# A change to a kernel

A Trainium2 kernel in raw Bass. Each change is traced through the code before it is run; then its result is given, and at the end why.

## The inputs

From the reference program:

~~~python
D_MODEL = 1024
BATCH = 1
SEQ = 2048
DEPTH = 1
D_MIX = D_MODEL
HG_HEADS = 4
HG_DK = 64
HG_DV = 64
HG_WIDTH = HG_HEADS * HG_DV
HG_CHUNK = 64
POOL_WINDOWS = (2, 4, 8, 16)
POOL_GROUPS = len(POOL_WINDOWS)
POOL_GDIM = 64
POOL_WIDTH = POOL_GROUPS * POOL_GDIM
ATT_HEADS = 8
ATT_KV_HEADS = 2
ATT_HDIM = 64
ATT_WIDTH = ATT_HEADS * ATT_HDIM
WINDOW = 128
ATT_BLOCK = WINDOW
D_FF = 2816
CONV_WIDTH = 3
EPS = 1e-6
IN_COLS = (HG_HEADS * HG_DK, HG_HEADS * HG_DK, HG_WIDTH, HG_WIDTH, POOL_WIDTH,
           ATT_WIDTH, ATT_KV_HEADS * ATT_HDIM, ATT_KV_HEADS * ATT_HDIM)
IN_SPLITS = tuple(int(s) for s in np.cumsum(IN_COLS)[:-1])
D_IN = sum(IN_COLS)
kernel_name = 'hymba_style_hybrid_block'
_drawn_inputs = setup_inputs
def setup_inputs(seed: int = 0) -> dict:
    key = jax.random.key(seed)
    ks = jax.random.split(key, 20)
    def nrm(k, shape, scale):
        return jax.random.normal(k, shape, jnp.float32) * scale
    return {
        'x': nrm(ks[0], (BATCH, SEQ, D_MODEL), 1.0),
        'c': nrm(ks[1], (BATCH, D_MODEL), 1.0),
        'w_ada': nrm(ks[2], (DEPTH, D_MODEL, 6 * D_MODEL), D_MODEL ** -0.5),
        'b_ada': nrm(ks[3], (DEPTH, 6 * D_MODEL), 0.01),
        'g_pre_mix': 1.0 + nrm(ks[4], (DEPTH, D_MODEL), 0.1),
        'g_post_mix': 1.0 + nrm(ks[5], (DEPTH, D_MODEL), 0.1),
        'w_in': nrm(ks[6], (DEPTH, D_MODEL, D_IN), D_MODEL ** -0.5),
        'hg_lb_logits': nrm(ks[7], (DEPTH, HG_HEADS * HG_DK), 1.0),
        'hg_norm': 1.0 + nrm(ks[8], (DEPTH, HG_DV), 0.1),
        'pool_w': nrm(ks[9], (DEPTH, POOL_GROUPS, POOL_GDIM, POOL_GDIM), POOL_GDIM ** -0.5),
        'pool_scale': 1.0 + nrm(ks[10], (DEPTH, POOL_WIDTH), 0.1),
        'attn_sinks': nrm(ks[11], (DEPTH, ATT_HEADS), 1.0),
        'w_out': nrm(ks[12], (DEPTH, D_MIX, D_MODEL), D_MIX ** -0.5),
        'g_pre_ffn': 1.0 + nrm(ks[13], (DEPTH, D_MODEL), 0.1),
        'g_post_ffn': 1.0 + nrm(ks[14], (DEPTH, D_MODEL), 0.1),
        'w_up': nrm(ks[15], (DEPTH, D_MODEL, 2 * D_FF), D_MODEL ** -0.5),
        'conv_w': nrm(ks[16], (DEPTH, CONV_WIDTH, 2 * D_FF), CONV_WIDTH ** -0.5),
        'conv_b': nrm(ks[17], (DEPTH, 2 * D_FF), 0.01),
        'w_down': nrm(ks[18], (DEPTH, D_FF, D_MODEL), D_FF ** -0.5),
    }
def setup_inputs(seed=0):
    import zlib
    import numpy as np
    out = dict(_drawn_inputs(seed))
    spreads = {}
    factors = {'b_ada': 3.644, 'attn_sinks': 8.0, 'conv_b': 8.0}
    for name, (base, spread) in spreads.items():
        noise = np.random.default_rng([zlib.crc32(name.encode()), seed]).standard_normal(out[name].shape)
        drawn = base * np.exp(spread * noise) if base else spread * noise
        out[name] = jnp.asarray(drawn.astype(out[name].dtype))
    for name, factor in factors.items():
        out[name] = (out[name] * factor).astype(out[name].dtype)
    return out
~~~

## The kernel

This version passes the check below. Parts that the changes do not touch are left out, as marked.

~~~python
import concourse.bass as bass
from concourse import mybir
from contextlib import ExitStack
P = 128
D = 1024
S = 2048
BT = 512
NB = S // BT
TT = BT // P
KD = D // P
DIN = 2048
FF = 2816
# ... lines 13 to 30 left out
OFF_UP = tuple(U_IN + U_OUT + sum(U_UP[:f]) + KD * f for f in range(3))
OFF_DN = tuple(OFF_UP[f] + U_UP[f] for f in range(3))
UNITS = OFF_DN[2] + KD
# ... lines 34 to 37 left out
E_UP = (E_IN, E_DN0 + 2 * TT, E_DN0 + 2 * TT + U_UP[1])
EVACS = E_UP[2] + U_UP[2]
G_BANKS = (4, 7, 4, 7)
ADA_SETS = 6 * D // 512
ADA_PRE = 4
ADA_AFTER = {1: 4, 2: 5, 3: 6, 5: 7, 7: 8, 8: 9, 9: 10, 10: 11}
ADA_SLOT = ((0, 1), (2, 3), (4, 5), (6, 7), (0, 1), (2, 3), (8, 0), (1, 3), (8, 0), (1, 3), (7, 9), (0, 1))
ADA_BANK = 3
ADA_FIRST = (0, 2, 1, 3)
FILL_BANK = 7
FILL = {0: (13, 4, 8), 1: (14, 0, 2), 2: (14, 2, 5), 3: (14, 5, 8), 4: (15, 0, 2), 5: (15, 2, 4), 6: (15, 4, 6), 7: (15, 6, 8)}
# ... lines 49 to 55 stand in the diff
            ks, pair = kts[u % 4], kts[u % 4] + kts[u % 4 ^ 1]
            return False, (min(ks) - min(pair)) * 512, len(ks) * 512
    return True, (u % 2) * P, P
class Steps:
    def __init__(self, eng, sem, base=0):
        self.eng, self.sem, self.base, self.n = eng, sem, base, 0
    def __call__(self, ins):
        self.n += 1
        ins.then_inc(self.sem, 1)
        self.eng.wait_ge(self.sem, self.base + self.n)
def hymba_block(nc, x, c, w_ada, b_ada, g_pre_mix, g_post_mix, w_in, hg_norm, pool_w, pool_scale,
# ... lines 67 to 82 left out
    with ctx:
# ... lines 84 to 87 left out
        hTh = sb("hTh", [P, KD, BT], f32r)
        hTl = sb("hTl", [P, KD, BT], f32r)
        wt = sb("wt", [P, RING, 2, UK, P], f32r)
        wh, wl = wt[:, :, 0, :, :], wt[:, :, 1, :, :]
# ... lines 92 to 95 left out
        XT = sb("XT", [P, TT, D])
        T32 = sb("T32", [P, 2, BT])
        G = sb("G", [P, 2, D])
        ident = sb("ident", [P, P])
# ... lines 100 to 107 left out
        AB = sb("AB", [P, 2, 2, KD])
        GC = sb("GC", [P, 2, KD])
        cact = sb("cact", [P, KD])
        CA = sb("CA", [P, KD, 32])
# ... lines 112 to 124 left out
        rs = sb("rs", [P, 4, TT])
# ... lines 126 to 135 left out
        XN = sb("XN", [P, TT, D], fp32, nrm)
# ... lines 137 to 202 left out
        AWO = sb("AWO", [P, 4, 512], fp32, gk)
        gk.close()
        quarter = lambda y: y.rearrange("p (k n) -> p k n", n=512)
        AW = (quarter(XT[:, 0:2, :].rearrange("p t d -> p (t d)")), quarter(XT[:, 2:4, :].rearrange("p t d -> p (t d)")),
              AWA[:], AQ[:], quarter(ZB[:].rearrange("p a n -> p (a n)")),
              AWZ[:], AWQK[:], AWT[:], AWG[:], AWO[:])
        DG = AWT[:].rearrange("p k (a n) -> p (k a) n", n=P)
        RB = lambda e: G[:, e % 4 // 2, (e % 2) * 512:(e % 2) * 512 + 512]
        ada_bank = lambda e: ADA_FIRST.index(e) if e < ADA_PRE else ADA_BANK
        ada_turn = lambda e: ADA_FIRST.index(e) if e < ADA_PRE else e
# ... lines 213 to 219 stand in the diff
          prod_ready ph_ready p_ready y_added act_steps dve_steps dve_up act_ada pool_steps pe_fence dve_fence
          kept0 kept1 kept2 kept3 pair0 pair1 pair2 pair3""".split()
        s = {n: sem(n) for n in names}
        def split_place(u):
            chan, start, n = place(u)
            q = (u // 2) % 2
            if chan:
                return raw[:, q, :, start:start + n], wh[:, u % RING, :, :], wl[:, u % RING, :, :]
            return (raw[:, q, :, :].rearrange("p k n -> p (k n)")[:, start:start + n],
                    *(w[:, u % RING, :, :].rearrange("p k n -> p (k n)")[:, 0:n] for w in (wh, wl)))
        block = ctx.enter_context(nc.Block())
        @block.sync
        def _(sp):
# ... lines 233 to 252 left out
            sp.dma_start(XN[:], x_d[0:BT, :].rearrange("(t p) d -> p t d", p=P)).then_inc(s["next_loaded"], 16)
            load_set(2)
            load(0, w_in_d[:, :, IN_PAIRS[0] * P:IN_PAIRS[0] * P + 256], KD)
            load_set(1)
            load_set(3)
            load(1, w_in_d[:, :, IN_PAIRS[1] * P:IN_PAIRS[1] * P + 256], KD)
            sp.wait_ge(s["w_lo"], 2)
            load(0, w_in_d[:, :, IN_PAIRS[2] * P:IN_PAIRS[2] * P + 256], KD)
# ... lines 261 to 271 left out
            sp.sem_inc(s["out_stored"], 64)
# ... lines 273 to 288 left out
            def load_x(b):
                sp.wait_ge(s["pv_mm"], b * 8 + 8)
                sp.dma_start(XR[:], x_d[ds(b * BT, BT), :].rearrange("(t p) d -> p t d", p=P))\
                  .then_inc(s["x_loaded"], 16)
            def load_next(b):
                sp.wait_ge(s["prep_tr"], b * 16 + 16)
                sp.dma_start(XN[:], x_d[ds((b * BT + BT) % S, BT), :].rearrange("(t p) d -> p t d", p=P))\
                  .then_inc(s["next_loaded"], 16)
            def store_out(b, last=False):
                for t in range(TT - 1 if last else TT):
                    sp.wait_ge(s["fin_done"], b * 8 + TT + t + 1)
                    sp.dma_start(out_d[ds(b * BT + t * P, P), :], XT[:, t, :]).then_inc(s["out_stored"], 16)
                for h in range(2 if last else 0):
                    sp.wait_ge(s["fin_done"], b * 8 + 2 * TT + h)
                    half = slice(512 * h, 512 * h + 512)
                    sp.dma_start(out_d[ds(b * BT + 3 * P, P), half], XT[:, 3, half]).then_inc(s["out_stored"], 16)
            def first_block():
# ... lines 306 to 309 left out
                def load_pair(q, src):
                    free_raw(q)
                    load(q % 2, src, KD)
# ... lines 313 to 321 left out
                sp.wait_ge(s["prep_tr"], KD)
# ... lines 323 to 345 left out
                for f in range(3):
# ... lines 347 to 352 left out
                    for q in range(KD // 2):
# ... lines 354 to 359 left out
                for u in range(RING):
                    sp.wait_ge(s["unit_done"], UNITS + u - RING + 1)
                    fetch(u)
                store_out(0)
            def later_block(b, last):
                ub_ = b * UNITS
                def refill(u):
                    sp.wait_ge(s["unit_done"], ub_ + (u - RING + 1))
# ... lines 368 to 373 left out
                for f in range(3):
                    with sp.Fori(0, FH[f] // 2) as i:
                        for u in range(4):
                            sp.wait_ge(s["unit_done"], ub_ + i * 4 + (OFF_UP[f] + u - RING + 1))
# ... lines 378 to 380 left out
                    for u in range(KD):
                        refill(OFF_DN[f] + u)
                for u in range(0 if last else RING):
                    sp.wait_ge(s["unit_done"], ub_ + (UNITS + u - RING + 1))
# ... lines 385 to 390 left out
            sp.wait_ge(s["out_stored"], 64 * (NB + 1) + 16)
        @block.gpsimd
        def _(pool):
            step = Steps(pool, s["pool_steps"])
            step(pool.memset(ones[:], 1.0))
            step(pool.memset(ident[:], 0.0))
            step(pool.affine_select(out=ident[:], in_=ident[:], compare_op=ALU.not_equal, fill=1.0, base=0,
# ... lines 398 to 412 left out
            for q in range(2):
                step(pool.tensor_copy(eye[64 * q:64 * q + 64, :], ident[64 * q:64 * q + 64, 64 * q:64 * q + 64]))
# ... lines 415 to 442 left out
            for u in range(RING, OFF_UP[0]):
                pool.wait_ge(s["unit_done"], u - RING + 1)
                low(0, u)
            for f in range(3):
                with pool.Fori(0, FH[f] // 2) as i:
                    for u in range(4):
                        pool.wait_ge(s["unit_done"], i * 4 + (OFF_UP[f] + u - RING + 1))
                        low(i * 4, OFF_UP[f] + u)
                for u in range(KD):
                    pool.wait_ge(s["unit_done"], OFF_DN[f] + u - RING + 1)
                    low(0, OFF_DN[f] + u)
        @block.tensor
        def _(pe):
            mm, tr = nc.tensor.matmul, nc.tensor.transpose
# ... lines 457 to 461 left out
            tr(ps[:, 1, 0:91], stage[0:91, 0, :], ident[0:91, 0:91]).then_inc(s["stage_tr"], 1)
# ... lines 463 to 476 left out
            def prep_tiles(k):
                for t in range(TT):
                    ins = tr(ps[:, 4 + k % 4, t * P:t * P + P], XN[:, t, k * P:k * P + P], ident[:])
                ins.then_inc(s["prep_tr"], 1)
# ... lines 481 to 485 left out
            pe.wait_ge(s["xn_ready"], TT)
# ... lines 487 to 489 left out
            def gate_rows(i):
                pe.wait_ge(s["dg_ready"], i + 1)
                mm(ps[:, G_BANKS[i], :], ones[:], DG[:, 4 * i:4 * i + 4, :].rearrange("p a n -> p (a n)"),
                   start=True, stop=True).then_inc(s["g_mm"], 1)
            def one_block(b, first, last=False):
# ... lines 495 to 501 left out
                def k_tile(slot, k, bank):
                    w = wh[:, slot, k, :]
                    mm(ps[:, bank, :], w, hTh[:, k, :], start=(k == 0), stop=False)
                    mm(ps[:, bank, :], w, hTl[:, k, :], start=False, stop=False)
                    ins = mm(ps[:, bank, :], wl[:, slot, k, :], hTh[:, k, :], start=False, stop=(k == KD - 1))
                    if k == KD - 1:
                        ins.then_inc(s["unit_done"], 1)
# ... lines 509 to 514 left out
                def product_tm(u, n, ks, ph, parts, first, last, bank_free=None):
# ... lines 516 to 527 left out
                    ins.then_inc(s["unit_done"], 1)
                def k_tiles(u, k0, k1, halfway=None):
                    if k0 == 0:
                        weights(u)
                        if u > 12:
                            pe.wait_ge(s["acc_taken"], eb_ + u)
                        elif u == 12:
                            pe.wait_ge(s["level_taken"], b * 13 + 11)
                        elif first and u >= ADA_BANK:
                            pe.wait_ge(s["acc_taken"], u - ADA_BANK + 1)
                        elif not first and u >= RING:
                            pe.wait_ge(s["acc_taken"], eb_ + (u - RING + 1))
                    for k in range(k0, k1):
                        if u == 0:
                            pe.wait_ge(s["t32_split"], tb - 8 + k + 1)
# ... lines 543 to 552 left out
                def transposed(k, bank, tiles):
                    for t in tiles:
                        ins = tr(ps[:, bank, t * P:t * P + P], XN[:, t, k * P:k * P + P], ident[:])
                    return ins
                def token_major(xs, src, level=0):
                    if level:
                        pe.wait_ge(s["level_taken"], b * 13 + (2 * level + 1))
                    for x_, f in zip(xs, src):
                        pe.wait_ge(s["tok_taken"], b * 7 + (x_ - 1)) if x_ > 1 else None
                        for i in range(4):
                            ins = tr(ps[:, 6 + x_ % 2, i * P:i * P + P], f(i), ident[:])
# ... lines 564 to 566 left out
                def level(o, tok):
# ... lines 568 to 573 left out
                    else:
                        fenced(s["qk_ready"], b + 1)
                    for t in range(TT):
                        for j in range(2):
                            for c in range(2):
                                for par in range(2):
# ... lines 580 to 582 left out
                                    if o:
                                        col = (2 * t + j) * 32
                                        ins = mm(ps[to, 4 + 2 * (o % 2) + par, col:col + 32],
                                                 ZB[r, (o - 1) % 2, j * BT + tok0:j * BT + tok0 + 64],
                                                 ZR[r, (o - 1) % 2, j * TT + t, 32 * c:32 * c + 32], start=True, stop=True)
                                    else:
                                        col = 2 * t + j
                                        ins = mm(ps[to, 4 + par, col:col + 1], R[r, j, tok0:tok0 + 64], ones[r, 0:1],
                                                 start=True, stop=True)
                    ins.then_inc(s["level_mm"], 1)
                if first:
# ... lines 594 to 602 left out
                    for k in range(4, KD):
                        pe.wait_ge(s["t32_ready"], k - 3)
# ... lines 605 to 607 left out
                    for i in (1, 2):
                        tr(ps[:, ADA_BANK, 128 * i:128 * i + 88], stage[0:88, i, :], ident[0:88, 0:88]).then_inc(s["stage_tr"], 1)
                    for k in range(4, KD):
# ... lines 611 to 614 left out
                def scores(x_):
# ... lines 616 to 618 left out
                    for j in range(2):
                        for c in range(2):
                            for par in range(2):
                                r = slice(64 * par, 64 * par + 64)
                                tok0 = t * P + 64 * c
                                ins = mm(ps[64 * c:64 * c + 64, 2 * (x_ % 2) + par, j * 256:j * 256 + 192],
                                         AQ[r, 2 * hh + j, tok0:tok0 + 64], KT[r, hh, tok0:tok0 + 192], start=True, stop=True)
                    ins.then_inc(s["s_mm"], 1)
                def chunk_states():
                    fenced(s["level_taken"], b * 13 + 9)
                    for n in range(NC):
                        r = slice(64 * (n % 2), 64 * (n % 2) + 64)
                        for h in range(HH):
                            col = (n // 2) * P + (h // 2) * 64
                            ins = mm(ps[64 * (h % 2):64 * (h % 2) + 64, 4 + n % 2, col:col + 64],
# ... lines 634 to 636 left out
                def tokens_v():
                    pe.wait_ge(s["acc_taken"], eb_ + 6)
                    token_major((0, 1), [two_tiles(UT, 0, g) for g in range(2)])
                def tokens_va():
                    pe.wait_ge(s["acc_taken"], eb_ + 8)
# ... lines 642 to 645 left out
                def tokens_g():
                    pe.wait_ge(s["acc_taken"], eb_ + 10)
# ... lines 648 to 667 left out
                pe.wait_ge(s["acc_taken"], eb_ + 12)
# ... lines 669 to 675 left out
                k_tiles(12, 2, KD)
                def pooling():
                    fenced(s["pool_ready"], b + 1)
                    for a in range(2):
                        for q in range(2):
                            r = slice(64 * q, 64 * q + 64)
                            ins = mm(ps[r, 5 + a, :], PW[r, a, r], R[r, a, :], start=True, stop=True)
                    ins.then_inc(s["pool_mm"], 1)
                def recurrence():
                    place = lambda t, h: (4 + h % 2, slice(t * P + (h // 2) * 64, t * P + (h // 2) * 64 + 64))
                    for t in range(TT):
                        for h in range(HH):
                            bank, cols = place(t, h)
                            for c in range(2):
                                r = slice(64 * c, 64 * c + 64)
                                ins = mm(ps[r, bank, cols], A[r, t, h, :], VH[r, t, h * 64:h * 64 + 64],
# ... lines 692 to 696 left out
                    for t in range(TT):
                        for h in range(HH):
                            bank, cols = place(t, h)
                            r = slice(64 * (h % 2), 64 * (h % 2) + 64)
                            for par in range(2):
                                cidx = 2 * t + par
                                ins = mm(ps[64 * par:64 * par + 64, bank, cols],
# ... lines 704 to 706 left out
                def transposed_probs(x_):
# ... lines 708 to 713 left out
                    for n in range(4):
                        ins = tr(ps[:, 4, n * P:n * P + P], SM[:, x_ % 3, n, :], ident[:])
                    ins.then_inc(s["p_tr"], 1)
                def weighted_values(x_):
# ... lines 718 to 724 left out
                    for c in range(2):
                        for par in range(2):
                            mm(ps[64 * par:64 * par + 64, 5 + c, 0:128], VA[:, t + 1, kv] if c else VS[:, t, kv],
                               PT[:, x_ % 2, 1, 2 * par:2 * par + 2, 64 * c:64 * c + 64], start=True, stop=False)
                    fenced(s["p_masked"], b * 16 + 2 * x_ + 2)
                    for c in range(2):
                        r = slice(64 * c, 64 * c + 64)
                        for par in range(2):
                            ins = mm(ps[64 * par:64 * par + 64, 5 + c, 0:128], VD[r, t, kv],
# ... lines 734 to 738 left out
                for x_ in range(8):
                    if x_ == 2:
                        pe.wait_ge(s["acc_taken"], eb_ + 14)
# ... lines 742 to 748 left out
                def out_unit(u):
# ... lines 750 to 753 left out
                    elif u < 4:
                        pe.wait_ge(s["t32_split"], tb + 2 * (i - 1))
                    product_tm(OFF_OUT + u, u // 4, OUT_K[i], 0, mixed, i == 0, i == 3,
                               None)
                def last_out_units():
                    flat = lambda w, v, j: w[:, (OFF_OUT + v) % RING, :, :].rearrange("p k n -> p (k n)")[:, j * 512:j * 512 + 512]
                    for t in range(TT):
                        for v in (6, 7):
                            if t == 0:
                                weights(OFF_OUT + v)
                            for j, k in enumerate(OUT_K[v % 4]):
                                h, l = mixed(k, t)
                                mm(ps[:, 4 + t, :], h, flat(wh, v, j), start=False, stop=False)
                                mm(ps[:, 4 + t, :], l, flat(wh, v, j), start=False, stop=False)
                                ins = mm(ps[:, 4 + t, :], h, flat(wl, v, j), start=False, stop=(v == 7 and j == 1))
                            if t == TT - 1:
                                ins.then_inc(s["unit_done"], 1)
# ... lines 771 to 774 left out
                def hgrn_channels(a, bank):
                    for t in range(TT):
                        ins = tr(ps[:, bank, t * P:t * P + P], O[:, t, a * P:a * P + P], ident[:])
# ... lines 778 to 781 left out
                pe.wait_ge(s["acc_taken"], eb_ + E_IN)
                hgrn_channels(1, 7)
                for u in range(1, U_OUT - 2):
                    if u == 2:
                        pooling()
                    if u == 4:
                        pe.wait_ge(s["t32_ready"], tb + 4)
                        if first:
                            pe.wait_ge(s["g_taken"], 4)
                    out_unit(u)
                    if first and u in (1, 3):
                        if u == 1:
                            pe.wait_ge(s["t32_ready"], tb + 2)
                        else:
                            pe.wait_ge(s["g_taken"], 2)
# ... lines 797 to 814 stand in the diff
                    for t in range(TT):
                        for v in (6, 7):
                            ks = DN_K[2][v % 4]
                            for j, k in enumerate(ks):
                                h, l = hidden(k, t)
                                mm(ps[:, 4 + t, :], h, flat(wh, v, j), start=False, stop=False)
                                mm(ps[:, 4 + t, :], l, flat(wh, v, j), start=False, stop=False)
                                ins = mm(ps[:, 4 + t, :], h, flat(wl, v, j), start=False, stop=(v == 7 and j == len(ks) - 1))
                            if t == TT - 1:
                                ins.then_inc(s["unit_done"], 1)
                            elif v == 7:
                                ins.then_inc(s["tile_done"], 1)
                for f in range(3):
                    with pe.Fori(0, FH[f] // 2) as i:
                        def bank(u):
                            weights(OFF_UP[f] + u, i)
                            if f == 0:
                                pe.wait_ge(s["t32_ready"], tb + (4 + u + 1))
                            if f == 2:
                                pe.wait_ge(s["y_added"], b * 16 + (8 + u + 1))
                            pe.wait_ge(s["acc_taken"], eb_ + i * 4 + (E_UP[f] + u - 3))
                        if f == 0:
# ... lines 837 to 844 stand in the diff
                                    k_tile(1, k - 1, 1)
                        for u in range(2 if f == 0 else 0, 4):
                            bank(u)
                            for k in range(KD):
                                k_tile(u, k, u)
                    for u in range(KD):
                        i = u % 4
                        late = 1 if first else 0
                        if f == 2 and not last and u in (0, 1 + late, 2 + late):
                            if u == 0:
                                pe.wait_ge(s["xn_ready"], b * 8 + 12)
                                pe.wait_ge(s["y_added"], b * 16 + 16)
                            for k in range(4) if u == 0 else (2 * (u - late) + 2, 2 * (u - late) + 3):
                                if k >= 4:
                                    pe.wait_ge(s["t32_ready"], tb + (12 + k - 3))
                                transposed(k, 4 + k % 4, range(TT)).then_inc(s["prep_tr"], 1)
                        weights(OFF_DN[f] + u)
                        free = None
                        if u < 4:
                            pe.wait_ge(s["p_ready"], b * NFF + (J0[f] + DN_K[f][i][-1] + 1))
                            if u == 0:
                                free = ("acc_taken", eb_ + (E_UP[f] + U_UP[f] - 3))
                        elif f == 1 and u == 4:
                            free = ("acc_taken", eb_ + (E_DN0 + 5))
                        elif f == 2 and u == 4:
                            if last:
                                pe.wait_ge(s["y_added"], b * 16 + 16)
                            else:
                                pe.wait_ge(s["t32_ready"], tb + 20)
# ... lines 874 to 882 left out
        def _(act):
# ... lines 884 to 889 left out
            def next_square(t):
                act.activation(T32[:].rearrange("p a n -> p (a n)"), XN[:, t, :], ACT.Square,
                               accum_out=ss[:, 0, t:t + 1]).then_inc(s["next_sq"], 1)
            def next_inv_rms(count):
# ... lines 894 to 896 left out
                act.activation(rs[:, 0, :], ss[:, 0, :], ACT.Exp, scale=-0.5).then_inc(s["next_r"], 1)
# ... lines 898 to 914 left out
            for k in range(KD):
# ... lines 916 to 920 left out
                act.wait_ge(s["prep_tr"], k + 1)
                if k >= 2:
                    act.wait_ge(s["t32_split"], k - 1)
                act.activation(T32[:, k % 2, :], ps[:, 4 + k % 4, :], ACT.Identity, scale=AB[:, 0, 0, k:k + 1],
                               bias=AB[:, 0, 1, k:k + 1]).then_inc(s["t32_ready"], 1)
# ... lines 926 to 928 left out
            def one_block(b, first, last=False):
                ub_, eb_, tb = b * UNITS, b * EVACS, b * 20 + 8
                step = Steps(act, s["act_steps"], b * ACT_STEPS)
                def refill(base, u, n=None):
                    if not first or (isinstance(u, int) and u >= UNITS):
                        return
                    act.wait_ge(s["unit_done"], base + (u - RING + 1))
# ... lines 936 to 947 left out
                def tile_done(ph, n, t):
                    if t < TT - 1:
                        act.wait_ge(s["tile_done"], b * 24 + (6 * ph + 3 * n + t + 1))
                    else:
                        off = (OFF_OUT,) + OFF_DN
                        act.wait_ge(s["unit_done"], ub_ + (off[ph] + 4 * n + 4))
                def inv_rms(z, t, width, src, junk, signal):
                    step(act.activation(junk, src, ACT.Square, accum_out=ss[:, z, t:t + 1]))
                    step(act.activation(ss[:, z, t:t + 1], ss[:, z, t:t + 1], ACT.Ln, scale=1.0 / width, bias=eps[:]))
                    act.activation(rs[:, z, t:t + 1], ss[:, z, t:t + 1], ACT.Exp, scale=-0.5).then_inc(s[signal], 1)
                def to32(q, src, scale=None, bias=None):
                    act.wait_ge(s["t32_split"], tb + (q - 1))
                    if scale is None:
                        ins = act.activation(T32[:, q % 2, :], src, ACT.Copy)
                    elif bias is None:
                        ins = act.activation(T32[:, q % 2, :], src, ACT.Identity, scale=scale)
                    else:
                        ins = act.activation(T32[:, q % 2, :], src, ACT.Identity, scale=scale, bias=bias)
                    ins.then_inc(s["t32_ready"], 1)
                def prep(z, k):
                    act.wait_ge(s["prep_tr"], b * 16 + (8 if z else 16) + k + 1)
                    bank = k if z else 4 + k % 4
                    to32((4 if z else 12) + k, ps[:, bank, :], AB[:, z, 0, k:k + 1], AB[:, z, 1, k:k + 1])
                def take(e, dst):
                    act.activation(dst, ps[:, unit_bank(e, first), :], ACT.Copy).then_inc(s["acc_taken"], 1)
                def done(u):
                    act.wait_ge(s["unit_done"], ub_ + (u + 1))
# ... lines 975 to 980 left out
                act.wait_ge(s["acc_taken"], eb_ + 2)
# ... lines 982 to 985 left out
                act.activation(T1[:], T1[:], ACT.Ln, bias=ones[:, 0:1]).then_inc(s["softplus"], 1)
# ... lines 987 to 997 left out
                act.wait_ge(s["acc_taken"], eb_ + 4)
# ... lines 999 to 1001 left out
                act.wait_ge(s["logk"], b + 1)
                act.activation(K[:], F[:], ACT.Exp).then_inc(s["k_ready"], 1)
# ... lines 1004 to 1025 left out
                act.wait_ge(s["acc_taken"], eb_ + 7)
# ... lines 1027 to 1099 left out
                act.wait_ge(s["out_stored"], b * 64 + 64)
# ... lines 1101 to 1132 left out
                if first:
                    for i in range(4):
                        if i == 2:
                            refill(ub_, OFF_OUT + 6)
                        act.wait_ge(s["g_mm"], i + 1)
                        act.activation(G[:, i // 2, (i % 2) * 512:(i % 2) * 512 + 512], ps[:, G_BANKS[i], :], ACT.Copy)\
                           .then_inc(s["g_taken"], 1)
                def half_squares(t, n):
                    tile_done(0, n, t)
                    act.activation(T32[:, n, :], ps[:, 4 * n + t, :], ACT.Square, accum_out=(
                        ss[:, 1, t:t + 1] if n else oh[:, 0, t:t + 1])).then_inc(s["half_ready"], 1)
                act.wait_ge(s["t32_split"], tb + 4)
# ... lines 1145 to 1153 left out
                def post_mix(t):
# ... lines 1155 to 1159 left out
                    act.activation(rs[:, 1, t:t + 1], ss[:, 1, t:t + 1], ACT.Exp, scale=-0.5).then_inc(s["fin_r"], 1)
                def norm2(t):
                    act.wait_ge(s["fin_done"], b * 8 + t + 1)
                    inv_rms(2, t, D, XT[:, t, :], XN[:, t, :], "prep_r")
# ... lines 1164 to 1168 left out
                for k in range(KD):
# ... lines 1170 to 1172 left out
                def up_step(f, i, last=False):
                    base, m = ub_ + i * 4, b * (2 * NFF) + i * 4 + 2 * J0[f]
                    jb = b * NFF + i * 2 + J0[f]
                    def take_up(u):
                        act.wait_ge(s["unit_done"], base + (OFF_UP[f] + u + 1))
                        act.wait_ge(s["conv_done"], m + (u + 1))
                        act.activation(ub[:, u, 2:], ps[:, u, :], ACT.Copy).then_inc(s["acc_taken"], 1)
# ... lines 1180 to 1199 left out
                for f in range(3):
# ... lines 1201 to 1203 left out
                    for u in range(KD):
# ... lines 1205 to 1207 left out
                        if f == 0 and u in (3, 7):
                            for t in range(TT):
                                tile_done(1, u // 4, t)
                                act.activation(Y[:, t, (u // 4) * 512:(u // 4) * 512 + 512], ps[:, 4 * (u // 4) + t, :],
                                               ACT.Copy).then_inc(s["acc_taken"], 1)
                        if f == 1 and u < TT and not last:
                            if u == 0:
                                act.wait_ge(s["next_loaded"], b * 16 + 32)
                                act.wait_ge(s["t32_split"], tb + 12)
# ... lines 1217 to 1229 left out
                if last:
# ... lines 1231 to 1234 left out
                    for t in range(TT):
# ... lines 1236 to 1238 left out
                        act.activation(rs[:, 3, t:t + 1], ss[:, 3, t:t + 1], ACT.Exp, scale=-0.5).then_inc(s["fin_r"], 1)
                    return
                for t in range(TT):
                    act.wait_ge(s["y_added"], b * 16 + (8 + 12 + t + 1))
                    inv_rms(3, t, D, Y[:, t, :], XN[:, t, :], "fin_r")
                assert step.n == ACT_STEPS, step.n
# ... lines 1245 to 1249 left out
        def _(dve):
            V = nc.vector
            tt, ts, stt = V.tensor_tensor, V.tensor_scalar, V.scalar_tensor_tensor
# ... lines 1253 to 1259 left out
            V.tensor_copy(VT[:], ps[:, 1, 0:91]).then_inc(s["stage_taken"], 1)
            dve.wait_ge(s["stage_taken"], 1)
            dve.wait_ge(s["act_ada"], 1)
            pre_(ts(cact[:], cact[:], 1.0, None, ALU.add))
            pre_(V.reciprocal(cact[:], cact[:]))
            tt(CA[:], cact[:].unsqueeze(2).to_broadcast([P, KD, 32]), VT[:, 82:90].unsqueeze(2).to_broadcast([P, KD, 32]),
               ALU.mult).then_inc(s["cact_ready"], 1)
            dve.wait_ge(s["next_r"], 1)
            for t in range(TT):
                ts(XN[:, t, :], XN[:, t, :], rs[:, 0, t:t + 1], None, ALU.mult).then_inc(s["xn_ready"], 1)
# ... lines 1270 to 1275 left out
            def scale_and_shift(z):
                sh, sc = (MOD[:, 24 * z + 8 * i:24 * z + 8 * i + 8] for i in range(2))
                pre_(stt(AB[:, z, 0, :], sc, 1.0, VT[:, 48 + 16 * z:56 + 16 * z], ALU.add, ALU.mult))
                return pre_(V.tensor_copy(AB[:, z, 1, :], sh)) if z else V.tensor_copy(AB[:, z, 1, :], sh)
            def diagonals(z):
                pre_(tt(GC[:, z, :], MOD[:, 24 * z + 16:24 * z + 24], VT[:, 56 + 16 * z:64 + 16 * z], ALU.mult))
                for n in range(8):
                    ins = ts(DG[:, 8 * z + n, :], ident[:], GC[:, z, n:n + 1], None, ALU.mult)
# ... lines 1284 to 1287 left out
            def first_scale_and_shift(half):
# ... lines 1289 to 1293 left out
                V.tensor_copy(AB[:, 0, 1, k4], four(MOD)[:, 0, :]).then_inc(s["ab_ready"], 1)
            first_scale_and_shift(0)
            def split_first(k):
                dve.wait_ge(s["t32_ready"], k + 1)
                pre_(V.tensor_copy(hTh[:, k, :], T32[:, k % 2, :]))
                tt(hTl[:, k, :], T32[:, k % 2, :], hTh[:, k, :].bitcast(fp32), ALU.subtract).then_inc(s["t32_split"], 1)
# ... lines 1300 to 1303 left out
            for k in range(4, KD):
                split_first(k)
            dve.wait_ge(s["stage_tr"], 3)
            for i in range(2):
                V.tensor_copy(CW[:, 2 * i:2 * i + 2, :].rearrange("p a n -> p (a n)"),
# ... lines 1309 to 1312 left out
            pre_(V.tensor_copy(sinks[:].rearrange("p g (par j) -> p g par j", par=2),
                               sink[:].rearrange("p (g j par) -> p g par j", g=2, j=2)))
            pre_(ts(nsinks[:], sinks[:], -1.0, None, ALU.mult))
            for q in range(2):
                r = slice(64 * q, 64 * q + 64)
                pre_(tt(PW[r, :, r], PW32[r], invw[r].unsqueeze(2).to_broadcast([64, 2, 64]), ALU.mult))
            pre_(V.reciprocal(corr[:], corr[:]))
            for a in range(2):
                pre_(ts(corr[:, a, :], corr[:, a, :], wcol[:, a:a + 1], 1.0, ALU.mult, ALU.max))
            def one_block(b, first, last=False):
                eb_, tb = b * EVACS, b * 20 + 8
# ... lines 1324 to 1333 stand in the diff
                step(stt(T2[:].rearrange("p a n -> p (a n)"), F[:].rearrange("p a n -> p (a n)"), 0.0,
                         T1[:].rearrange("p a n -> p (a n)"), ALU.min, ALU.subtract))
                tt(F[:], T2[:], F[:], ALU.subtract).then_inc(s["logk"], 1)
                flat = lambda y: y[:].rearrange("p a n -> p (a n)")
                for a in range(2):
                    V.tensor_tensor_scan(B[:, a, :], cmask[:], T2[:, a, :], 0.0, ALU.mult, ALU.add)\
                        .then_inc(s["b_ready"], 1)
                def chunks(y):
                    return y[:].rearrange("p a (n w) -> p (a n) w", w=CH)
                def level_sub(l):
                    w = LEVELS[l]
# ... lines 1345 to 1356 left out
                def level_take(o):
# ... lines 1358 to 1371 left out
                    for g in range(2):
# ... lines 1373 to 1377 left out
                        V.copy_predicated(dst, m.bitcast(i32), src).then_inc(s["level_taken"], 1)
                def row_max(x_):
# ... lines 1380 to 1384 left out
                    if first and t == 0:
                        pre_(V.tensor_copy(quarters[0:64, :, 1, :], wide_(negs[0:64])))
                    step(V.copy_predicated(quarters[:, :, 2, :], wide_(older[:, 0, :]).bitcast(i32),
                                           wide_(negs[:]) if first and t == 0 else quarters[:, :, 0, :]))
                    step(V.tensor_reduce(st[:, 0, v, :], rows, axis=AX, op=ALU.max))
                    step(stt(st[:, 1, v, :], st[:, 0, v, :], -(AD ** -0.5), nsinks[:, hh, :], ALU.mult, ALU.min))
                    tt(st[:, 2, v, :], sinks[:, hh, :], st[:, 1, v, :], ALU.add).then_inc(s["row_max"], 1)
                def normalised(x_):
# ... lines 1393 to 1396 left out
                    V.reciprocal(st[:, 5, v, :], st[:, 5, v, :]).then_inc(s["recip"], 1)
                    dve.wait_ge(s["recip"], b * 8 + x_ + 1)
                    for n in (2, 3):
                        ts(SM[:, v, n, :], SM[:, v, n, :], st[:, 5, v, n:n + 1], None, ALU.mult).then_inc(s["p_norm"], 1)
# ... lines 1401 to 1412 left out
                def window_pairs(a):
                    dve.wait_ge(s["acc_taken"], eb_ + 15 + a)
                    step(ts(PV[:, a, 0:16], PVc[:, a, :], 1.0, None, ALU.mult))
# ... lines 1416 to 1441 left out
                dve.wait_ge(s["k_ready"], b + 1)
                level_mul(0)
                tt(R[:], Q[:], K[:], ALU.mult).then_inc(s["qk_ready"], 1)
# ... lines 1445 to 1470 left out
                V.tensor_copy(VS[0:64], VA[64:128, 0:TT, :]).then_inc(s["vd_ready"], 1)
                V.tensor_copy(VS[64:128], VA[0:64, 1:, :]).then_inc(s["vd_ready"], 1)
# ... lines 1473 to 1485 left out
                for x_ in range(8):
# ... lines 1487 to 1493 left out
                    if x_ == 1:
                        V.tensor_reduce(oss[:, 0, :], T1o, axis=AX, op=ALU.add).then_inc(s["oss_ready"], 1)
# ... lines 1496 to 1514 left out
                step(ts(corr[:].rearrange("p a n -> p (a n)"), ones[:, 0:32], 1.0, None, ALU.mult))
                step(ts(PVc[:], PV[:, :, BT:BT + 16], 1.0, None, ALU.mult))
                n_pre = pre_.n
                step(V.tensor_copy(SS[:, 0, :, :], SS[:, NC, :, :]))
                step(V.tensor_copy(KT[:, :, 0:WIN], KT[:, :, BT:BT + WIN]))
                step(V.tensor_copy(VA[:, 0, :], VA[:, TT, :]))
                for a in range(2):
                    split(2 + a, 2 + a)
                def tile_done(ph, n, t):
                    if t < TT - 1:
                        dve.wait_ge(s["tile_done"], b * 24 + (6 * ph + 3 * n + t + 1))
                    else:
                        off = (OFF_OUT,) + OFF_DN
                        dve.wait_ge(s["unit_done"], b * UNITS + (off[ph] + 4 * n + 4))
                for t in range(TT):
                    dve.wait_ge(s["half_ready"], b * (2 * TT + 1) + t + 1)
                    tt(XN[:, t, 0:512], ps[:, t, :], G[:, 0, 0:512], ALU.mult).then_inc(s["premul"], 1)
                dve.wait_ge(s["x_loaded"], b * 16 + 16)
                def post_mix(t):
                    dve.wait_ge(s["half_ready"], b * (2 * TT + 1) + TT + t + 2)
                    step(tt(XN[:, t, 512:], ps[:, 4 + t, :], G[:, 0, 512:], ALU.mult))
                    dve.wait_ge(s["premul"], b * TT + t + 1)
                    dve.wait_ge(s["fin_r"], b * 2 * TT + t + 1)
                    stt(XT[:, t, :], XN[:, t, :], rs[:, 1, t:t + 1], XR[:, t, :], ALU.mult, ALU.add).then_inc(s["fin_done"], 1)
# ... lines 1539 to 1543 left out
                for k in range(KD):
                    split(4 + k, k)
                def finished(t, part):
                    dve.wait_ge(s["fin_r"], b * 2 * TT + TT + t + 1)
                    stt(XT[:, t, part], XN[:, t, part], rs[:, 3, t:t + 1], XT[:, t, part], ALU.mult, ALU.add)\
                        .then_inc(s["fin_done"], 1)
                for f in range(3):
                    with dve.Fori(0, FH[f] // 2) as i:
                        m = b * (2 * NFF) + i * 4 + 2 * J0[f]
                        jb = b * NFF + i * 2 + J0[f]
                        up = Steps(dve, s["dve_up"], (b * (NFF // 2) + i + J0[f] // 2) * UP_STEPS + n_pre)
                        def conv(u):
# ... lines 1556 to 1559 left out
                            up(ts(ub[:, u, 0:2], edge, 1.0, None, ALU.mult))
                            dve.wait_ge(s["acc_taken"], eb_ + i * 4 + (E_UP[f] + u + 1))
                            up(ts(cv[:, u, :], ub[:, u, 2:], tap(2), tap(3), ALU.mult, ALU.add))
                            up(ts(edge, ub[:, u, BT:], 1.0, None, ALU.mult))
# ... lines 1564 to 1588 left out
                    for n in range(2 if f else 0):
                        for t in range(TT):
                            tile_done(f + 1, n, t)
                            if f == 1:
                                dve.wait_ge(s["acc_taken"], eb_ + (E_DN0 + 4 * n + t + 1))
# ... lines 1594 to 1602 left out
                        if f == 1 and n == 0 and not last:
                            dve.wait_ge(s["next_r"], b + 2)
                            for t in range(TT):
                                ts(XN[:, t, :], XN[:, t, :], rs[:, 0, t:t + 1], None, ALU.mult).then_inc(s["xn_ready"], 1)
# ... lines 1607 to 1610 left out
                for t in range(TT):
                    dve.wait_ge(s["fin_r"], b * 2 * TT + TT + t + 1)
                    step(stt(XN[:, t, :], Y[:, t, :], rs[:, 3, t:t + 1], G[:, 1, :], ALU.mult, ALU.mult))
                    tt(XT[:, t, :], XT[:, t, :], XN[:, t, :], ALU.add).then_inc(s["fin_done"], 1)
# ... lines 1615 to 1636 left out
~~~

## The check

Each version is built for the chip and then run in the instruction-level simulator with its race detector on. The run must end, and the outputs must be finite and agree with the reference within bounds. A version can fail by a data race, a semaphore race, a deadlock, NaN or inf, wrong values, a read of memory that it has not written, or a refusal by the build. The simulator fills memory that was never written with NaN and refuses most reads of bytes that still belong to an earlier tile.

## Change 1, to the kernel above

~~~diff
--- before.py
+++ after.py
@@ -49,7 +49,7 @@
 def ada_use(e, h):
     slot = ADA_SLOT[e][h]
     return slot, sum(s == slot for p in ADA_SLOT[:e] for s in p) + 1
-ACT_STEPS, DVE_STEPS, UP_STEPS = 28, 97, 16
+ACT_STEPS, DVE_STEPS, UP_STEPS = 28, 77, 16
 def place(u):
     for off, kts in ((OFF_OUT, OUT_K),) + tuple(zip(OFF_DN, DN_K)):
         if off <= u < off + 8:
@@ -213,7 +213,7 @@
         unit_bank = lambda u, first: FILL_BANK if u >= 12 else u % ADA_BANK if first else u % RING
         ps = ctx.enter_context(nc.psum_tensor("ps", [P, 8, 512], fp32))
         names = """ada0 ada1 ada2 ada3 ada4 ada5 ada6 ada7 ada8 ada9 ada_taken ada_col ident_ready params2 mod_read ab_ready next_loaded next_sq next_r raw0 raw1 w_hi w_lo unit_done ada_mm params const_ready stage_tr stage_taken cact_ready dg_ready
-          g_mm g_taken x_loaded out_stored prep_r xn_ready prep_tr t32_ready t32_split acc_taken softplus logk k_ready qk_ready
+          g_mm g_taken x_loaded out_stored prep_r xn_ready prep_tr t32_ready t32_hi t32_split acc_taken softplus logk k_ready qk_ready
           b_ready q_softplus q_sub q_exp q_ready bexp qe_ready kdd kdexp kd_ready lev_sub lev_exp z_ready level_mm level_taken
           tok_tr tok_taken dstate_mm state_ready pool_ready pool_mm intra_mm hgo_mm hgo_taken oss_ready or_ready g_softplus g_sub g_exp o_squared o_ready hgt_tr
           k_copied att_hi att_lo p_norm p_norm_a recip vd_ready p_masked s_mm row_max probs es_ready p_tr p_copied pv_mm tile_done half_ready premul fin_r fin_done conv_done gelu_done
@@ -797,18 +797,22 @@
                         for i in (u - 1, u):
                             gate_rows(i)
                 last_out_units()
+                def last_tile(k):
+                    mm(ps[:, k, 3 * P:4 * P], XT[:, TT - 1, k * P:k * P + P], XN[:, TT - 1, 0:P],
+                       start=True, stop=True).then_inc(s["prep_tr"], 1)
                 for t in range(TT):
                     pe.wait_ge(s["xn_ready"], b * 8 + 4 + t + 1)
                     for k in range(4):
-                        ins = transposed(k, k, (t,))
                         if t == TT - 1:
-                            ins.then_inc(s["prep_tr"], 1)
+                            last_tile(k)
+                        else:
+                            transposed(k, k, (t,))
                     if t == TT - 2:
                         pe.wait_ge(s["fin_done"], b * 8 + 4)
                         for k in range(4, KD):
                             transposed(k, k, range(3))
-                for k in range(4, KD):
-                    transposed(k, k, (TT - 1,)).then_inc(s["prep_tr"], 1)
+                for k in range(4, 6):
+                    last_tile(k)
                 def last_down_units():
                     flat = lambda w, v, j: w[:, (OFF_DN[2] + v) % RING, :, :].rearrange("p k n -> p (k n)")[:, j * 512:j * 512 + 512]
                     weights(OFF_DN[2] + 7)
@@ -837,8 +841,15 @@
                             bank(0)
                             for k in range(KD + 1):
                                 if k < KD:
+                                    pe.wait_ge(s["t32_hi"], b * 20 + (4 + k + 1))
+                                    mm(ps[:, 0, :], wh[:, 0, k, :], hTh[:, k, :], start=(k == 0), stop=False)
+                                    mm(ps[:, 0, :], wl[:, 0, k, :], hTh[:, k, :], start=False, stop=False)
                                     pe.wait_ge(s["t32_split"], tb + (4 + k + 1))
-                                    k_tile(0, k, 0)
+                                    ins = mm(ps[:, 0, :], wh[:, 0, k, :], hTl[:, k, :], start=False, stop=(k == KD - 1))
+                                    if k == KD - 1:
+                                        ins.then_inc(s["unit_done"], 1)
+                                if k < 2:
+                                    last_tile(6 + k)
                                 if k == 0:
                                     bank(1)
                                 else:
@@ -1324,10 +1335,14 @@
                 step = Steps(dve, s["dve_steps"], b * DVE_STEPS)
                 def normalise(t):
                     dve.wait_ge(s["prep_r"], b * TT + t + 1)
+                    if t == TT - 1:
+                        ts(XN[:, t, 0:P], ident[:], rs[:, 2, t:t + 1], None, ALU.mult).then_inc(s["xn_ready"], 1)
+                        return
                     ts(XN[:, t, :], XT[:, t, :], rs[:, 2, t:t + 1], None, ALU.mult).then_inc(s["xn_ready"], 1)
                 def split(q, k):
                     dve.wait_ge(s["t32_ready"], tb + (q + 1))
-                    step(V.tensor_copy(hTh[:, k, :], T32[:, q % 2, :]))
+                    V.tensor_copy(hTh[:, k, :], T32[:, q % 2, :]).then_inc(s["t32_hi"], 1)
+                    dve.wait_ge(s["t32_hi"], b * 20 + (q + 1))
                     tt(hTl[:, k, :], T32[:, q % 2, :], hTh[:, k, :].bitcast(fp32), ALU.subtract)\
                         .then_inc(s["t32_split"], 1)
                 dve.wait_ge(s["softplus"], b + 1)
~~~

### Trace

1. Hunks in order.
 - Hunk 1: DVE_STEPS goes from 97 to 77.
 - Hunk 2: new semaphore `t32_hi`.
 - Hunk 3: PE, token tile 3 of the second norm. `last_tile(k)` is a matmul of `XT[:, 3, k*P:...]` with `XN[:, 3, 0:P]` into bank k, columns 384 to 511, incrementing `prep_tr`. k = 0..3 run in the t loop, k = 4, 5 after it.
 - Hunk 4: PE, up projection with f == 0. Unit 0's products are reordered around `t32_hi` and `t32_split`, and `last_tile(6 + k)` runs for k < 2.
 - Hunk 5: DVE. `normalise(3)` writes a scaled identity to XN[:, 3, 0:128]. `split` signals `t32_hi` instead of `dve_steps`.

2. Does the step constant agree? `tb = b * 20 + 8` gives 20 splits per block after 8 prologue splits, which are done by `split_first` under `pre_`. Each of the 20 lost one `step`, and 97 - 20 = 77. `t32_hi` gets one increment per split and none from `split_first`, so base b*20 without the 8 is right. For b = 0, q = 4 waits 5; for b = 1, q = 0 waits 21. The counts agree.

3. Is the algebra right? The matmul gives out[m, n] = sum over p of XT[p, k*128+m] * XN[p, n]. With XN = diag(rs) this is XT[n, k*128+m] * rs[n], the same as transposing the normalised tile. Both operands are fp32 in SBUF, and the output is 128 fp32 columns of one bank, which is legal. `start=True` clears the written bits of the bank but not its data (the Trainium skill, PSUM page), and tiles 0 to 2 there accumulate nothing further. The values hold.

4. Are the operands of k = 0..5 ready? PE waits `xn_ready` at b*8+4+4 before t = 3; this is the increment of the new `ts`. XT[:, 3, :] comes from `post_mix`, and PE waits `fin_done` b*8+4 at t = 2. Tiles 0 to 2 of banks 4 to 7 are transposed under that same wait. This part is ordered.

5. Does unit 0's new order change the sum? For each k it adds wh*hTh, wl*hTh, then wh*hTl. `start` is on the first product at k = 0 and `stop` on the last at k = 7. The hi products wait `t32_hi` b*20+4+k+1, which is q = 4+k. The lo product waits `t32_split`. `unit_done` is incremented once per pass. All three terms are present and nothing is read early.

6. Can ACT starve on the first trip? `prep(1, k)` waits `prep_tr` b*16+8+k+1. In block 0 the prologue leaves 8; k = 0..5 bring it to 14. PE at k = 0 needs only q = 4, which needs `prep_tr` 9. It then issues `last_tile(6)`, count 15, and at k = 1 `last_tile(7)`, count 16. `bank(1)` needs q = 5. No cycle forms on the first trip.

7. How often does the added call run? The enclosing lines are `for f in range(3):`, `with pe.Fori(0, FH[f] // 2) as i:`, then `if f == 0:` and `bank(0)`. The hunk's eight old lines are exactly 837 to 844, directly beneath `if f == 0:`, so no test on `i` stands between. `k < 2` is a Python test and does not restrict trips. FH is not printed, but NFF is 2816 / 128 = 22 channel tiles over three parts, and each down phase takes its tiles in four groups. A slot addressed as up to `len(ks) * 512` columns, with UK = 8 as the KD loads suggest, holds two, so each part is at most 8 and FH[0] is at least 6. That gives three or four trips. The waits already in this body are harmless when repeated, but the added increment of `prep_tr` is not.

8. Run the counts for block 0, taking FH[0] = 8. Trip 0 ends with `prep_tr` = 16. Trip 1 issues `last_tile(6)` and `last_tile(7)` again, giving 17 and 18. Trip 2 gives 19 and 20, and trip 3 gives 21 and 22. With three trips the end is 20. The intended value is 16 until the next block's first transposes during f = 2.

9. What does a repeated call read? It reads XN[:, 3, 0:128]. `load_next(0)` waits only `sp.wait_ge(s["prep_tr"], b * 16 + 16)` before its DMA over all of XN. That is met in trip 0, so it no longer covers the reads of trips 1 to 3. The place of `load_next` in the SP queue is left out, so weight fetches ahead of it might delay it. Nothing printed orders the later PE reads before the DMA write.

10. Are rewrites of banks 6 and 7 themselves unordered against ACT's first-trip reads? PE passes `t32_split` tb+12 at k = 7 of trip 0, after ACT moved k = 7 to T32. Those particular reads are closed.

11. Follow the inflated count into f = 2. PE, before down unit 0, waits `xn_ready` and `y_added`, then does `transposed(k, 4 + k % 4, ...)` for k = 0..3 with `prep_tr` increments meant to be 17..20. ACT's `prep(0, k)` waits `b * 16 + 16 + k + 1`, that is 17 for k = 0. That value was already reached in trip 1. The remaining wait in `to32` is `t32_split` tb+11, which concerns T32 and not bank 4. ACT may read bank 4 while PE is still computing or writing it. With at least 20 counted, k = 0 to 3 all lose their ordering, and the PSUM page warns that such access to one bank and quadrant is a collision. This does not depend on where SP places the load.

12. Does it persist? In block 1, `prep(1, 0)` waits 25, while the count before its second-norm tiles is already at least 28, so those reads are uncovered too. Only PE increments `prep_tr`, in order, so the failure is missing order on memory rather than competing incrementers. No wait asks for more than arrives, so a hang is not suggested.

13. Weighing: the algebra, the step constant and the hi/lo split hold. The moved `last_tile(6 + k)` sits in a runtime loop and repeats both its read of XN and its `prep_tr` increment. The forecast is a data race: first PE's reads of XN against the DMA of the next block in phase f = 0 of block 0, or, if SP issues that late, ACT's reads of banks 4 to 7 against PE's transposes. Wrong values could follow but would be met later.

Verdict before the run: it fails with a data race (chance of passing: 4 in 100).

### Result

The version failed with a data race.

~~~text
RaceCondition: Single-core race (core 0)
WRITE(XN) without proper synchronization with prior op READ(XN) which is PE instruction #1513, but this WRITE is only synchronized with PE instructions through #1505. The current op is SDMA packets on HWDGE queue of SP (qSPDynamicHW) engines 0,1,2,3,4,5,6,7,8,9,10,11,12,13,14,15 (#97 on engine 0).
Prior Instruction I-2943 :  PE Matmult out=[dt.float32@ps_set+3968:[[4096, 128], [1, 128]]] in=[dt.float32@XN_set+3072:[[4096, 128], [1, 128]], dt.float32@XT_set+3968:[[4096, 128], [1, 128]]] start_tensor_calc=True stop_tensor_calc=True tile_size=(128, 128) tile_position=(0, 0)  update:S[prep_tr]++1
Current Instruction I-183 :  SP DMACopy wait:S[prep_tr]>=16 out=[dt.float32@XN_set:[[4096, 128], [1024, 4], [1, 1024]]] in=[dt.float32@in_x_dram_set+524288:[[1024, 128], [131072, 4], [1, 1024]]] queue=qSPDynamicHW mode=Copy oob_is_err=True cce_op=AluOpType.bypass single_packet=False ant_dge_precooked=True  update:S[next_loaded]+=16
~~~

## Trying a fix

Step 9 found this fault. `I-2943` is `last_tile(7)`: its output 3968 is bank 7, column 384. `I-183` is `load_next(0)`. #1513 is the eighth matmul after #1505, likely the preceding trip's last; `prep_tr` had reached 16 in trip 0. Both calls must run once, before the loop.

~~~diff
--- before.py
+++ after.py
@@ -812,5 +812,5 @@
                         for k in range(4, KD):
                             transposed(k, k, range(3))
-                for k in range(4, 6):
+                for k in range(4, KD):
                     last_tile(k)
                 def last_down_units():
@@ -849,6 +849,4 @@
                                     if k == KD - 1:
                                         ins.then_inc(s["unit_done"], 1)
-                                if k < 2:
-                                    last_tile(6 + k)
                                 if k == 0:
                                     bank(1)
~~~

Each block now issues `last_tile` eight times, all before the loop, so `prep_tr` 16 covers every read of XN by the second norm, and the f = 2 transposes again count from 17. Banks 6 and 7 are written where the passing kernel wrote them, after the same waits. The `t32_hi` split and the scaled identity stay. The remaining risk is a later fault that the early stop hid, such as a `dve_steps` or `t32_hi` count in block 1; both were recounted and agree. Chance of passing: 88 in 100.

The patched version passed the check.

The pass confirms that the calls in the loop were the fault, and shows no second one; the patched version was not run on a chip. It is a cure: the sixteenth increment again follows the last XN read of the second norm. It gives up the overlap of `last_tile(6)` and `last_tile(7)` with unit 0. "Both calls must run once, before the loop" holds for once per block, but a first trip peeled from the loop could hold them too.

## Why change 1 failed

A wait for 16 by itself covers nothing after the sixteenth increment, so the last counted read has to be the buffer's last read unless something else orders the later reads before the write. The rule comes from the code and the message. Before the change the transposes for k = 6 and 7 stood ahead of `pe.Fori`, where each ran once per block.

The reported read likely yields an unused value, since banks 6 and 7 were already taken. The surplus increments could do harm on a chip (not run), where ACT may read a bank before its transposes.

The trace in hindsight. Step 7 decided it, by placing the calls in the runtime loop; steps 8 and 9 gave the released wait and the exact pair. The result settles step 9's doubt: the work ahead of the load on the SP queue does not save the read. Step 7 inferred FH and the slot width from left-out lines, though any second trip suffices. Recounted for step 12: 20 after three trips and eight more in f = 2 make 28, against a wait of 25. Step 11's early ACT reads rest on left-out ACT lines and remain not run. The patched version has neither that fault nor step 12's, because its increments are outside the loop.

To carry over. When a once-per-block read with a semaphore increment is moved into a loop body, check on how many trips it runs: a Python test on an inner variable, like `k < 2`, does not limit the trips of a runtime loop around it. Recount the semaphore over every trip against the absolute waits that release the buffer.
